# A change to a kernel

A Trainium2 kernel in Tile. Each change is traced through the code before it is run; then its result is given, and at the end why.

## The inputs

From the reference program:

~~~python
D_MODEL = 2048
BATCH = 1
SEQ = 512
DEPTH = 1
PLE_DIM = 256
RMS_EPS = 1e-6
N_HEADS = 16
QK_NOPE_DIM = 128
QK_ROPE_DIM = 64
V_HEAD_DIM = 128
QK_HEAD_DIM = QK_NOPE_DIM + QK_ROPE_DIM
Q_LORA_RANK = 768
KV_LORA_RANK = 512
ROPE_THETA = 10000.0
Q_BLOCK = 128
D_RNN = D_MODEL
RNN_BLOCKS = 16
RNN_BLOCK_DIM = D_RNN // RNN_BLOCKS
CONV_WIDTH = 4
LRU_C = 8.0
PEER_HEADS = 8
N_KEYS = 128
N_EXPERTS = N_KEYS * N_KEYS
PEER_QUERY_DIM = 256
PEER_HALF = PEER_QUERY_DIM // 2
PEER_TOPK = 16
PEER_CHUNK = 128
IN_SPLITS = (Q_LORA_RANK, KV_LORA_RANK, QK_ROPE_DIM, D_RNN, D_RNN, D_MODEL, D_MODEL)
IN_WIDTH = Q_LORA_RANK + KV_LORA_RANK + QK_ROPE_DIM + 2 * D_RNN + 2 * D_MODEL
kernel_name = 'hybrid_mla_rglru_peer_block'
~~~

The reference program's inputs, by name, type and shape:

~~~text
x: float32 [1, 512, 2048]
p: float32 [1, 1, 512, 256]
attn_norm: float32 [1, 2048]
w_in: float32 [1, 2048, 9536]
b_gate: float32 [1, 4096]
q_norm: float32 [1, 768]
w_uq: float32 [1, 768, 3072]
kv_norm: float32 [1, 512]
w_ukv: float32 [1, 512, 4096]
w_attn_o: float32 [1, 2048, 2048]
conv_w: float32 [1, 4, 2048]
conv_b: float32 [1, 2048]
w_rg_a: float32 [1, 16, 128, 128]
b_rg_a: float32 [1, 16, 128]
w_rg_x: float32 [1, 16, 128, 128]
b_rg_x: float32 [1, 16, 128]
lru_lambda: float32 [1, 2048]
w_rnn_o: float32 [1, 2048, 2048]
w_out: float32 [1, 2048, 2048]
ffn_norm: float32 [1, 2048]
w_peer_q: float32 [1, 2048, 2048]
peer_subkeys: float32 [1, 8, 2, 128, 128]
peer_u: float32 [1, 16384, 2048]
peer_v: float32 [1, 16384, 2048]
ple_norm: float32 [1, 2048]
w_ple_gate: float32 [1, 2048, 2048]
w_ple_proj: float32 [1, 256, 2048]
final_norm: float32 [2048]
~~~

## The kernel

This version passes the check below. Parts that the changes do not touch are left out, as marked.

~~~python
from collections import deque
import numpy as np
import concourse.bass as bass
from concourse import mybir
F32 = mybir.dt.float32
F32R = mybir.dt.float32r
I32 = mybir.dt.int32
U32 = mybir.dt.uint32
BF16 = mybir.dt.bfloat16
AF = mybir.ActivationFunctionType
OP = mybir.AluOpType
AX = mybir.AxisListType
PSUM = bass.MemoryType.PSUM
DRAM = bass.MemoryType.DRAM
T = 512
D = 2048
NB = 4
KD = D // 128
H = 16
EPS = 1e-6
# ... lines 21 to 34 stand in the diff
_COLS = {}
_off = 0
for _n, _k in (("attn_norm", 16), ("b_gate", 32), ("q_norm", 6), ("kv_norm", 4), ("conv_w", 64), ("conv_b", 16),
               ("b_rg_a", 16), ("b_rg_x", 16), ("lru_lambda", 16), ("ffn_norm", 16), ("ple_norm", 16),
               ("final_norm", 16)):
    _COLS[_n] = (_off, _k)
    _off += _k
NVEC = _off
def body(tc, A, dbg=None):
    nc = tc.nc
    with (
        tc.tile_pool(name="const", bufs=1) as cp,
        tc.tile_pool(name="gran", bufs=16) as gp,
        tc.tile_pool(name="wts", bufs=2) as wp,
        tc.tile_pool(name="work", bufs=2) as kp,
        tc.tile_pool(name="psum", bufs=2, space=PSUM) as pp,
        tc.tile_pool(name="scratch", bufs=1, space=DRAM) as dp,
        tc.manual_schedule(),
    ):
        Block(tc, A, dbg, cp, gp, wp, kp, pp, dp).run()
class Block:
    def __init__(self, tc, A, dbg, cp, gp, wp, kp, pp, dp):
        self.tc, self.nc, self.A, self.dbg = tc, tc.nc, A, dbg
        self.cp, self.gp, self.wp, self.kp, self.pp, self.dp = cp, gp, wp, kp, pp, dp
        self.bg = deque()
# ... lines 60 to 63 left out
    def gran(self, name, shape=(128, 4, T), dt=F32):
        return self.gp.tile(list(shape), dt, name=name, tag="g8")
    def work(self, name, shape=(128, T), dt=F32):
        return self.kp.tile(list(shape), dt, name=name, tag="w2", bufs=13)
# ... lines 68 to 71 left out
    def bank(self, name):
        return self.pp.tile([128, T], F32, name=name, tag=name, bufs={"acc": 3, "sc": 2, "tr": 2, "sm": 1}[name])
# ... lines 74 to 76 left out
        if self.dbg is not None and name in self.dbg:
            self.nc.sync.dma_start(self.dbg[name], ap)
    def col(self, name, k):
        return self.vec[:, _COLS[name][0] + k:_COLS[name][0] + k + 1]
    def split(self, hi, lo, src):
        self.nc.scalar.activation(hi, src, AF.Copy)
        self.nc.vector.tensor_tensor(lo, src, hi.bitcast(F32), OP.subtract)
    def split_gain(self, hi, lo, src, g):
        self.nc.scalar.activation(hi, src, AF.Copy, scale=g)
        self.nc.vector.scalar_tensor_tensor(lo, src, g, hi.bitcast(F32), op0=OP.mult, op1=OP.subtract)
# ... lines 87 to 89 left out
    def square_sum(self, acc, src, first, eng=None):
        nc = self.nc
        if first:
            nc.scalar.activation(acc, src, AF.Square)
        else:
            sq = self.work("sq")
            nc.scalar.activation(sq, src, AF.Square)
            (eng or nc.vector).tensor_tensor(acc, acc, sq, OP.add)
    def rstd(self, out, acc, dim):
        nc = self.nc
        ps = self.bank("sm")
        accs = acc if isinstance(acc, list) else [acc]
        for tb in range(NB):
            for i, a in enumerate(accs):
                nc.tensor.matmul(ps[:, tb:tb + 1], a[:, tb * 128:(tb + 1) * 128], self.ones[:, 0:1], start=i == 0,
                                 stop=i == len(accs) - 1)
        v = self.small("rv", (128, NB))
        nc.vector.tensor_scalar(v, ps[:, 0:NB], 1.0 / dim, EPS, OP.mult, OP.add)
        r = self.small("rr", (128, NB))
        nc.gpsimd.tensor_tensor(r, v, self.mhalf, OP.pow)
        yield 1.0
        dg = self.work("diag", (128, NB, 128))
        for tb in range(NB):
            nc.vector.tensor_scalar(dg[:, tb], self.ident, r[:, tb:tb + 1], None, op0=OP.mult)
        yield 1.0
        ps = self.bank("sm")
        for tb in range(NB):
            nc.tensor.matmul(ps[:, tb * 128:(tb + 1) * 128], self.ones, dg[:, tb], start=True, stop=True)
        R = self.work("R")
        nc.scalar.activation(R, ps, AF.Copy)
        out.append(R)
        yield 1.0
    def background(self, us):
        self.credit = min(self.credit + us, 4.0) if self.bg else 0.0
        while self.bg and self.credit > 0.0:
            try:
                self.credit -= next(self.bg[0])
            except StopIteration:
                self.bg.popleft()
    def drain(self, flush=True):
        if self.dbg is not None:
            print("drain", [getattr(b, "__name__", b) for b in self.bg], len(self.later))
        while self.bg or (flush and self.later):
            if flush:
                due, self.later = self.later, []
                for x in due:
                    x[1]()
            self.credit = 0.0
            self.background(4.0)
    def defer(self, quarters, fn):
        self.later.append([quarters, fn])
# ... lines 141 to 161 left out
    def split_hi(self, un):
# ... lines 163 to 165 left out
        self.nc.scalar.activation(un["hi"], un["raw"], AF.Copy)
    def split_lo(self, un):
        n = un.get("n", 2048)
        c = int(n * un.get("pool", 0.3))
        for eng, x in ((self.nc.gpsimd, slice(0, c)), (self.nc.vector, slice(c, n))):
            if x.stop > x.start:
                eng.tensor_tensor(un["lo"][:, x], un["raw"][:, x], un["hi"][:, x].bitcast(F32), OP.subtract)
    def run_units(self, units):
        nc = self.nc
        n = len(units)
        for u, un in enumerate(units):
            if u > 0 and "post" in units[u - 1]:
                units[u - 1]["post"]()
# ... lines 179 to 183 left out
            for s in range(4):
# ... lines 185 to 193 left out
                if "step" in un:
                    un["step"](s)
                self.quarter(un.get("bg", 6.0) / 4.0, un.get("rate", 1.0))
        if "post" in units[-1]:
            units[-1]["post"]()
    def proj_unit(self, w, src, post, K=KD, n=T, bank="acc", **kw):
        hold = {}
        def mms(hi, lo):
            ps = hold["ps"] = self.bank(bank)
            wk = kcols(hi, lo, K)
            return chunks(mm_list(ps[:, :n], [(wk[k], src(k)) for k in range(K)]))
        return dict(w=w, mms=mms, post=lambda: post(hold["ps"]), **kw)
    def run(self):
        nc, A = self.nc, self.A
# ... lines 208 to 214 left out
        self.iota = self.const("iota", (128, 128))
        xg = [self.gran("xg") for _ in range(4)]
        nc.sync.dma_start(self.vec, A["vecs"])
        self.load(units[0])
        for g in range(4):
            nc.sync.dma_start(xg[g], A["xT"][:, 4 * g:4 * g + 4])
        self.load(units[1])
        nc.sync.dma_start(self.ident, A["ident"])
        mtmp = self.work("mtmp", (128, 128))
        nc.sync.dma_start(mtmp, A["mask"])
        nc.sync.dma_start(self.iota, A["iota"])
# ... lines 226 to 233 left out
        for g in range(4):
            self.zh.append(self.gran("zh", dt=F32R))
            self.zl.append(self.gran("zl", dt=F32R))
            for j in range(4):
                self.split_gain(self.zh[g][:, j], self.zl[g][:, j], xg[g][:, j], self.col("attn_norm", 4 * g + j))
# ... lines 239 to 241 left out
            for x in {0: (0,), 1: (), 2: (1,), 3: (2, 3)}[g]:
                for j in range(4):
                    eng, acc = (nc.gpsimd, accs[0]) if j < 2 else (nc.vector, accs[1])
                    new = x == 0 and j % 2 == 0
                    sq = acc if new else self.work("sq")
                    if j == 0:
                        eng.tensor_tensor(sq, xg[x][:, j], xg[x][:, j], OP.mult)
                    else:
                        nc.scalar.activation(sq, xg[x][:, j], AF.Square)
                    if not new:
                        eng.tensor_tensor(acc, acc, sq, OP.add)
        nc.vector.tensor_copy(self.ident_r, self.ident)
        nc.vector.tensor_copy(self.mask_r, mtmp)
        self.R = []
        first = units[0].pop("post")
        stats = self.rstd(self.R, accs, D)
        for q in (5, 6, 7):
            self.defer(q, lambda: next(stats))
        self.defer(7, first)
        self.defer(14, lambda: self.bg.append(self.softplus()))
# ... lines 262 to 279 stand in the diff
        nc = self.nc
        lam = self.vec[:, _COLS["lru_lambda"][0]:_COLS["lru_lambda"][0] + 16]
        self.sp8, self.nsp8 = self.const("sp8", (128, 16)), self.const("nsp8", (128, 16))
        e, y, y2, s = (self.small(n, (128, 16)) for n in ("spe", "spy", "spy2", "sps"))
        nc.scalar.activation(e, lam, AF.Abs)
        nc.scalar.activation(e, e, AF.Exp, scale=-1.0)
        nc.vector.tensor_scalar(y, e, 2.0, None, op0=OP.add)
        nc.vector.reciprocal(y, y)
        nc.vector.tensor_tensor(y, e, y, OP.mult)
# ... lines 289 to 301 left out
    def mixer_units(self):
        nc, A = self.nc, self.A
# ... lines 304 to 312 left out
        lat_units.append(self.proj_unit(A["w_in"][42], self.zsrc, self.kr_post))
        lat_units += [self.lat_unit(0, m, 6, 32, "q_norm", 768) for m in range(6)]
        first = lat_units[0]
        def tables():
            self.rope_g = self.gran("rope_g", (128, 2, T))
            nc.sync.dma_start(self.rope_g[:, 0], A["rope_c"])
            nc.sync.dma_start(self.rope_g[:, 1], A["rope_s"])
            self.lat = [self.gran("lat", dt=F32R) for _ in range(5)]
        first["start"] = tables
        units += lat_units
        units += [self.proj_unit(A["w_in"][43 + m], self.zsrc, self.gate_post(m)) for m in range(32)]
        return units
    def xr_unit(self, grp, g, j):
        nc, A = self.nc, self.A
        m = 4 * g + j
        def post(ps):
# ... lines 329 to 331 left out
            nc.vector.tensor_tensor(xr, ps, self.R[0], OP.mult)
            x_ = grp["xc"][:, j]
            nc.vector.tensor_scalar(x_, xr, self.col("conv_w", 48 + m), self.col("conv_b", m), OP.mult, OP.add)
            for w in (2, 1, 0):
                nc.vector.scalar_tensor_tensor(x_[:, 3 - w:], xr[:, :T - 3 + w], self.col("conv_w", 16 * w + m),
# ... lines 337 to 339 left out
            nc.sync.dma_start(graw, A["w_rg"][m])
            self.defer(0, lambda: self.split(xh, xl, x_))
            def gates():
                gl = self.work("ghl", (128, 2, 256), F32R)
                self.split(gl[:, 0], gl[:, 1], graw)
                self.defer(0, lambda: products(gl))
            def products(gl):
                for q, (dst, b) in enumerate((("rg", "b_rg_a"), ("ig", "b_rg_x"))):
                    pg = self.bank("tr")
                    qs = slice(q * 128, (q + 1) * 128)
                    self.mm3(pg, [((gl[:, 0, qs], gl[:, 1, qs]), (xh, xl))])
                    nc.scalar.activation(grp[dst][:, j], pg, AF.Sigmoid, bias=self.col(b, m))
                if j == 3:
                    self.defer(0, lambda: self.bg.append(self.recurrence(grp, g)))
            self.defer(1, gates)
        return self.proj_unit(A["w_in"][m], self.zsrc, post)
    def yr_unit(self, grp, g, j):
        nc, A = self.nc, self.A
        def post(ps):
            if j == 0:
                grp["yr"] = self.gran("yr")
            nc.vector.tensor_tensor(grp["yr"][:, j], ps, self.R[0], OP.mult)
            if j == 3:
                self.bg.append(self.branch(grp, g))
        return self.proj_unit(A["w_in"][16 + 4 * g + j], self.zsrc, post)
# ... lines 365 to 386 left out
    def branch(self, grp, g):
# ... lines 388 to 394 left out
        self.defer(2, lambda: nc.sync.dma_start(self.y_d[g], yr))
# ... lines 396 to 398 left out
    def lat_unit(self, off, m, K, base, gname, dim):
        nc, A = self.nc, self.A
        def post(ps):
            if m == 0:
                self.lraw = [self.gran("lraw") for _ in range((K + 3) // 4)]
# ... lines 404 to 406 left out
            nc.vector.tensor_tensor(d, ps, self.R[0], OP.mult)
            self.square_sum(self.lsum, d, m == 0)
            if m == K - 1:
                Rl = []
                self.bg.append(self.rstd(Rl, self.lsum, dim))
                self.bg.append(norm(raw, Rl))
        def norm(raw, Rl):
            for k in range(K):
                d = raw[k // 4][:, k % 4]
                nc.vector.tensor_tensor(d, d, Rl[0], OP.mult)
                self.split_gain(self.lat_at(off + k), self.lat_at(10 + off + k), d, self.col(gname, k))
                yield 1.3
        return self.proj_unit(A["w_in"][base + m], self.zsrc, post)
    def rope(self, dst_h, dst_l, src):
# ... lines 421 to 424 left out
        def rest():
            nc.gpsimd.tensor_tensor(sw, sw, self.rope_g[:, 1], OP.mult)
            nc.vector.tensor_tensor(src, src, self.rope_g[:, 0], OP.mult)
            self.defer(0, lambda: rest2())
        def rest2():
            nc.vector.tensor_tensor(src, src, sw, OP.add)
            self.split(dst_h, dst_l, src)
        self.defer(1, rest)
    def kr_post(self, ps):
        self.kpe_h, self.kpe_l = self.work("kpe_h", dt=F32R), self.work("kpe_l", dt=F32R)
        t = self.work("t1")
        self.nc.vector.tensor_tensor(t, ps, self.R[0], OP.mult)
        self.defer(0, lambda: self.rope(self.kpe_h, self.kpe_l, t))
    def gate_post(self, m):
        nc = self.nc
        def post(ps):
            t = self.work("t1")
            nc.vector.tensor_tensor(t, ps, self.R[0], OP.mult)
            nc.scalar.activation(t, t, AF.Sigmoid, bias=self.col("b_gate", m))
            nc.scalar.dma_start(self.gates_d[m], t)
        return post
# ... lines 446 to 456 left out
    def unit_a(self, pair, hp):
        nc = self.nc
        hold = {}
        def mms(hi, lo):
            hold["r"], hold["q"] = self.bank("acc"), self.bank("acc")
# ... lines 462 to 464 left out
        def step(s):
            if s == 2:
                t = self.work("t1")
                nc.scalar.activation(t, hold["r"], AF.Copy)
                qr = pair["qr"] = self.gran("qr", (128, 2, T), F32R)
                self.rope(qr[:, 0], qr[:, 1], t)
        def post():
            qk = pair["qk0"] = self.gran("qk", (128, 4, T), F32R)
            self.split(qk[:, 0], qk[:, 1], hold["q"])
        return dict(w=self.A["w_uq"][hp][:, :1536], n=1536, mms=mms, post=post, step=step, rate=1.0)
    def unit_b(self, pair, hp):
        hold = {}
        def mms(hi, lo):
# ... lines 478 to 480 left out
            hold["k"] = [self.bank("acc"), self.bank("acc")]
# ... lines 482 to 484 left out
            for th in range(2):
                ps = hold["v"][th] = self.bank("acc" if th == 0 else "tr")
                for tb in (2 * th, 2 * th + 1):
                    pairs = []
                    for k in range(4):
                        ch, cl = self.ckv(k)
                        ts = slice(tb * 128, (tb + 1) * 128)
                        vs = slice(1024 + k * 256, 1280 + k * 256)
                        pairs.append(((ch[:, ts], cl[:, ts]), (hi[:, vs], lo[:, vs])))
                    lst = mm_list(ps[:, (tb % 2) * 256:(tb % 2 + 1) * 256], pairs)
                    if tb % 2 == 0:
# ... lines 496 to 499 left out
        def v_split(th):
            vv = pair["vv"]
            ps = hold["v"][th].rearrange("p (b n) -> p b n", b=2)
            self.split(vv[:, 0, 2 * th:2 * th + 2], vv[:, 1, 2 * th:2 * th + 2], ps)
        def step(s):
            if s == 1:
                self.split(pair["qk0"][:, 2], pair["qk0"][:, 3], hold["k"][0])
            if s == 2:
                qk = pair["qk1"] = self.gran("qk", (128, 4, T), F32R)
                self.split(qk[:, 2], qk[:, 3], hold["k"][1])
            if s == 3:
                v_split(0)
        def post():
            v_split(1)
            self.attn.append([0, self.attend(pair, hp, 0)])
        return dict(w=self.A["w_ukv"][hp], mms=mms, post=post, step=step, rate=1.5)
    def unit_c(self, pair, hp):
        def post(ps):
            self.split(pair["qk1"][:, 0], pair["qk1"][:, 1], ps)
            self.attn.append([0, self.attend(pair, hp, 1)])
        return self.proj_unit(self.A["w_uq"][hp][:, 1536:], self.cq, post, K=6, n=T, rate=0.5) | {"n": 768}
    def attend(self, pair, hp, j):
# ... lines 522 to 524 left out
        hb = slice(64 * j, 64 * j + 64)
        P = []
        pg = self.gran("pg", (128, 2048))
        def scores(i):
            n = (i + 1) * 128
            qs = slice(i * 128, n)
            ps = self.bank("sc")
# ... lines 532 to 537 left out
            for z, (o, a, b) in enumerate(mms):
# ... lines 539 to 550 left out
        def transposed(kb):
            ps = self.bank("tr")
# ... lines 553 to 557 left out
            self.split(ph[:, :n], pl[:, :n], ps[:, :n])
            return ph[:, :n], pl[:, :n]
        def values(kb, pt):
            vh, vl = (vv[:, x, kb, j * 128:(j + 1) * 128] for x in range(2))
            for z, (a, b) in enumerate(((vh, pt[0]), (vh, pt[1]), (vl, pt[0]))):
# ... lines 563 to 578 left out
        po = self.bank("sm")
# ... lines 580 to 594 left out
        nc.scalar.activation(t, po, AF.Copy)
        nc.scalar.dma_start(self.o_d[2 * hp + j], t)
    def out_units(self):
        nc, A = self.nc, self.A
        self.mix_d = self.dram("mix_d", (16, 128, T))
        self.h1_d = self.dram("h1_d", (128, 16, T))
        self.pp_d = self.dram("pp_d", (128, 16, T))
        Y, O, Mh = ([], []), ([], []), ([], [])
        M, self.h1 = [], []
        hsum, self.R2 = [], []
# ... lines 605 to 611 left out
        def y_split():
            for k in range(KD):
                t = self.work("yt")
                nc.sync.dma_start(t, self.y_d[k // 4][:, k % 4])
                self.split(*grow(Y, k, "yhl"), t)
        def o_split():
            for k in range(KD):
# ... lines 619 to 621 left out
                self.split(*grow(O, k, "ohl"), t)
                yield 4.0
        def m_split(ks):
            for k in ks:
                self.split(*grow(Mh, k, "mhl"), M[k // 4][:, k % 4])
        def rnn_unit(m):
            hold = {}
            def start():
                if m == 0:
                    y_split()
                if m == 3:
                    self.bg.append(o_split())
                hold["g"] = self.work("gt")
                nc.sync.dma_start(hold["g"], self.gates_d[16 + m])
            def post(ps):
                g = hold["g"]
                nc.vector.tensor_tensor(g, ps, g, OP.mult)
                self.defer(1, lambda: nc.sync.dma_start(self.mix_d[m], g))
            return self.proj_unit(A["w_rnn_o"][m], lambda k: pair_at(Y, k), post, start=start)
        def attn_unit(m):
            hold = {}
            def start():
                if m == 0:
                    self.drain()
# ... lines 646 to 650 left out
            def post(ps):
# ... lines 652 to 656 left out
            return self.proj_unit(A["w_attn_o"][m], lambda k: pair_at(O, k), post, start=start)
        def out_unit(m):
            def start():
                if m % 4 == 0:
                    self.h1.append(self.gran("h1"))
                    nc.sync.dma_start(self.h1[-1], A["xT"][:, m:m + 4])
                if m == 12:
                    pr = self.gran("pr", (128, 2, T))
                    self.psp = self.gran("psp", (128, 4, T), F32R)
                    nc.sync.dma_start(pr, A["pT"])
                    self.defer(6, lambda: self.split(self.psp[:, 0:2], self.psp[:, 2:4], pr))
            def post(ps):
# ... lines 669 to 672 left out
                self.square_sum(hsum[0], d, m == 0)
                if m % 4 == 3:
                    g = m // 4
                    self.dump("h1_%d" % g, self.h1[g])
                    self.defer(1, lambda: nc.sync.dma_start(self.h1_d[:, 4 * g:4 * g + 4], self.h1[g]))
                if m == 15:
                    self.bg.append(self.rstd(self.R2, hsum[0], D))
                    self.bg.append(self.make_z2())
            return self.proj_unit(A["w_out"][m], lambda k: pair_at(Mh, k), post, start=start)
        def pp_unit(half):
            hold = []
            def mms(hi, lo):
                parts = []
                for j in range(8):
                    w = kcols(hi[:, 256 * j:256 * j + 256], lo[:, 256 * j:256 * j + 256], 2)
                    ps = self.bank("acc") if j % 4 < 3 else self.bank("tr")
                    hold.append(ps)
                    lst = mm_list(ps, [(w[k], (self.psp[:, k], self.psp[:, 2 + k])) for k in range(2)])
                    parts.append(lst)
                return [parts[0] + parts[1], parts[2] + parts[3], parts[4] + parts[5], parts[6] + parts[7]]
# ... lines 693 to 702 stand in the diff
    def make_z2(self):
        nc = self.nc
# ... lines 705 to 711 stand in the diff
            nc.scalar.activation(self.z2(k)[0], d, AF.Copy, scale=self.col("ffn_norm", k))
        def low(k):
            zh, zl = self.z2(k)
            nc.vector.scalar_tensor_tensor(zl, self.h1[k // 4][:, k % 4], self.col("ffn_norm", k), zh.bitcast(F32),
                                           op0=OP.mult, op1=OP.subtract)
        for k in range(KD + 1):
            if k < KD:
                normed(k)
            if k > 0:
                low(k - 1)
            yield 1.1
# ... lines 723 to 729 stand in the diff
    def peer_units(self):
        nc, A = self.nc, self.A
        self.S = []
        units = [self.q_unit(m) for m in range(16)]
        ng = 128 // EG
        nl = E0 // EG
        self.g_d = self.dram("g_d", (ng, 128, TD // TG, EG, TG))
        self.a_d = self.dram("a_d", (nl, 128, EG, TD))
        self.wcur, self.nxt, self.accs, self.sums = {}, {}, [], []
        self.h2, self.eh, self.el, self.av, self.xn, self.slotT = [], [], [], [], [], []
        lag = [self.u_unit(i2) for i2 in range(E0)]
        def begin_bg():
# ... lines 742 to 748 stand in the diff
                units += [self.u_unit(g * EG + e) for e in range(EG)]
            units += [self.v_unit(g, c) for c in range(4)]
        return units
    def top16(self, vals, ov, oi):
        nc = self.nc
        n = vals.shape[1]
        c = 0.09 + n / 960.0
        alt = self.work("alt", (128, 256))[:, :n]
        nc.vector.max(ov[:, 0:8], vals)
# ... lines 758 to 763 left out
    def route(self, m):
# ... lines 765 to 772 left out
        for tb in range(NB):
            yield from self.top16(self.S[m // 4][:, m % 4, tb * 128:(tb + 1) * 128], tops[:, tb, m], topi[:, tb, m])
            if m % 2:
                cand = self.work("cand", (128, 16, 16))
                nc.vector.tensor_tensor(cand, tops[:, tb, m - 1].unsqueeze(2).to_broadcast([128, 16, 16]),
                                        tops[:, tb, m].unsqueeze(1).to_broadcast([128, 16, 16]), OP.add)
                yield 0.35
                yield from self.top16(cand.rearrange("p a b -> p (a b)"), self.best[:, tb, m // 2],
                                      self.bidx[:, tb, m // 2])
    def q_unit(self, m):
        nc = self.nc
        def post(ps):
            qh, ql = self.work("th", dt=F32R), self.work("tl", dt=F32R)
            self.split(qh, ql, ps)
            self.defer(0, lambda: scores(qh, ql))
        def scores(qh, ql):
            ps = self.bank("tr")
            for tb in range(NB):
                ts = slice(tb * 128, (tb + 1) * 128)
                ms = slice(m * 128, (m + 1) * 128)
                self.mm3(ps[:, ts], [((qh[:, ts], ql[:, ts]), (self.kh[:, ms], self.kl[:, ms]))])
            if m % 4 == 0:
# ... lines 795 to 801 stand in the diff
        for q in range(4):
            ps = self.bank("sm")
            for j in range(4):
                zh, zl = self.z2(4 * q + j)
                nc.tensor.matmul(ps[:, j * 128:(j + 1) * 128], zh[:, :128], self.ident_r, start=True, stop=False)
                nc.tensor.matmul(ps[:, j * 128:(j + 1) * 128], zl[:, :128], self.ident_r, start=False, stop=True)
            nc.scalar.activation(self.xn[0][:, q * 512:(q + 1) * 512], ps, AF.Copy)
            yield 0.5
    def lookup(self, tb):
        nc = self.nc
        if tb == 0:
            self.ix0, self.gat0 = self.small("ix0", (128, 128), I32), self.small("gat0", (128, 128))
        half = self.work("half", (128, 2, 128), U32)
        b2 = self.bidx[:, tb].rearrange("p h s -> p (h s)")
        nc.vector.tensor_scalar(half[:, 0], b2, 4, None, op0=OP.logical_shift_right)
        nc.vector.tensor_scalar(half[:, 1], b2, 15, None, op0=OP.bitwise_and)
        halff = self.work("halff", (128, 2, 128))
        nc.vector.tensor_copy(halff, half)
        topf = self.work("topf", (128, 8, 2, 16))
        nc.vector.tensor_copy(topf.rearrange("p h c k -> p (h c k)"), self.topi[:, tb].rearrange("p m k -> p (m k)"))
        ei = self.work("ei", (128, 2, 8, 16))
        yield 1.0
        for c in range(2):
            eq = self.gran("eq", (128, 8, 16, 16))
            nc.vector.tensor_tensor(
                eq.rearrange("p h s k -> p (h s) k"),
                halff[:, c].unsqueeze(2).to_broadcast([128, 128, 16]),
                self.iota[:, 0:16].unsqueeze(1).to_broadcast([128, 128, 16]), OP.is_equal)
            yield 2.2
            nc.vector.tensor_tensor(eq, eq, topf[:, :, c].unsqueeze(2).to_broadcast([128, 8, 16, 16]), OP.mult)
# ... lines 832 to 835 left out
        gf = self.gat0 if tb == 0 else self.work("gt", (128, 128))
        gt = gf.rearrange("p (h s) -> p h s", h=8)
        best = self.best[:, tb]
        nc.vector.tensor_tensor(gt, best, best[:, :, 0:1].to_broadcast([128, 8, 16]), OP.subtract)
# ... lines 840 to 842 left out
        nc.vector.tensor_reduce(gs, gt, AX.X, OP.add)
        nc.vector.reciprocal(gs, gs)
        nc.vector.tensor_tensor(gt, gt, gs.unsqueeze(2).to_broadcast([128, 8, 16]), OP.mult)
        yield 0.6
        if tb == 0:
            ef = self.work("ef", (128, 128))
            nc.vector.scalar_tensor_tensor(ef, e2[:, 0], 128.0, e2[:, 1], op0=OP.mult, op1=OP.add)
            nc.vector.tensor_copy(self.ix0, ef)
            self.dump("idx0", self.ix0)
            self.dump("gat0", gf)
# ... lines 853 to 876 stand in the diff
            if b < TD // 4:
                wait.append(hots(4 * b))
            if b >= 2:
                at, bt = wait.popleft()
                t0 = 4 * (b - 2)
# ... lines 882 to 901 stand in the diff
        av, xn = self.av[0], self.xn[0]
        dots, act, steps, rows = {}, {}, [], {}
        for g in range(128 // GS + 1):
            if g < 128 // GS:
                steps += [("u", s) for s in range(g * GS, (g + 1) * GS)]
            if g > 0:
                steps += [("v", s) for s in range((g - 1) * GS, g * GS)]
        n = 0
        for m, (kind, s) in enumerate(steps):
            while n < len(steps) and n - m < self.nrow:
                rows[n] = self.gran("row", (128, D))
                nc.gpsimd.indirect_dma_start(out=rows[n], out_offset=None, in_=self.A["peer_" + steps[n][0]],
# ... lines 914 to 934 left out
    def residual0(self):
        nc = self.nc
        for q in range(4):
            ps = self.bank("sm")
# ... lines 939 to 941 left out
            d = self.h2[q][:, :, :128]
            nc.vector.tensor_tensor(d, ps.rearrange("p (j t) -> p j t", j=4), d, OP.add)
            yield 0.6
            for j in range(4):
                d = self.h2[q][:, j, 128:]
                nc.vector.tensor_tensor(d, self.yacc(4 * q + j), d, OP.add)
                yield 0.5
    def last_add(self, k, ps):
        d = self.h2[k // 4][:, k % 4, 128:]
        self.nc.vector.tensor_tensor(d, ps, d, OP.add)
    def residual(self, k):
# ... lines 953 to 958 left out
        d = self.h2[k // 4][:, k % 4]
        self.split_gain(self.eh[-1][:, k % 4], self.el[-1][:, k % 4], d, self.col("ple_norm", k))
        self.square_sum(self.sums[0], d, k == 0, eng=nc.gpsimd)
    def yacc(self, d):
        if not self.accs:
            self.accs = [self.gran("yacc", (128, 5, TD)) for _ in range(3)] + [self.work("yacc15", (128, 1, TD))]
        return self.accs[d // 5][:, d % 5]
    def w_tile(self, t, e):
        hi, lo = self.work("wh", (128, TD), F32R), self.work("wl", (128, TD), F32R)
        self.split(hi, lo, t)
        self.wcur[e] = (hi, lo)
    def u_unit(self, i2):
        nc = self.nc
        hold = {}
        lag = i2 < E0
        def start():
            if not lag:
                gt = hold["gt"] = self.work("gtile", (128, TD))
                nc.sync.dma_start(gt.rearrange("p (c t) -> p c t", t=TG), self.g_d[i2 // EG, :, :, i2 % EG])
            if i2 == 128 - EG + 1:
                self.drain()
                for q in range(4):
                    self.h2.append(self.gran("h2"))
                    nc.sync.dma_start(self.h2[q], self.h1_d[:, 4 * q:4 * q + 4])
                self.bg.append(self.residual0())
        def post(ps):
            t = self.work("ga", (128, TD))
            nc.scalar.activation(t, ps[:, :TD], AF.Gelu_apprx_tanh)
            if lag:
                nc.scalar.dma_start(self.a_d[i2 // EG, :, i2 % EG], t)
            else:
                self.gate(t, hold["gt"])
                self.w_tile(t, i2 % EG)
        return self.proj_unit(self.A["u_t"][i2], lambda k: self.z2(k, 128), post, n=TD, bank="tr", start=start,
                              bg=BG_LAG if lag else BG_U, pool=1 if lag else POOL) | {"n": 2048}
    def fetch_gates(self, g, es):
        for e in es:
            gt = self.work("gtile", (128, TD))
            self.nc.sync.dma_start(gt.rearrange("p (c t) -> p c t", t=TG), self.g_d[g, :, :, e])
            self.nxt[g, e] = gt
    def fetch_acts(self, g):
        ta = self.gran("acts", (128, EG, TD))
        self.nc.sync.dma_start(ta, self.a_d[g])
        self.nxt[g] = [ta[:, e] for e in range(EG)]
    def gate(self, t, gt):
        self.nc.vector.tensor_tensor(t, t, gt, OP.mult)
    def gate_lagging(self, g):
        for e in range(EG):
            self.gate(self.nxt[g][e], self.nxt.pop((g, e)))
    def v_unit(self, g, c):
        nc = self.nc
        hold = {}
        nl, last = E0 // EG, 128 // EG - 1
        def mms(hi, lo):
            out = []
            hold["ps"] = [self.bank("acc" if d < 3 else "sc") for d in range(4)]
            order = [(d, e) for d in range(4) for e in range(EG)]
            if c == 0:
                order = [(d, e) for e in range(EG) for d in range(2)] + order[8:]
            for d, e in order:
                vs = slice(e * 512 + d * 128, e * 512 + (d + 1) * 128)
                wh, wl = self.wcur[e]
                out += [[hold["ps"][d][:, :TD], a, b, False, False]
                        for a, b in ((hi[:, vs], wh), (hi[:, vs], wl), (lo[:, vs], wh))]
                out[-3][3] = e == 0
                out[-1][4] = e == EG - 1
            return chunks(out)
        def add(d):
            k = 4 * c + d
            if g == last:
                self.last_add(k, hold["ps"][d][:, :TD])
                return
            y = self.yacc(k)
            if g == 0:
                nc.scalar.activation(y, hold["ps"][d][:, :TD], AF.Copy)
            else:
                nc.vector.tensor_tensor(y, hold["ps"][d][:, :TD], y, OP.add)
        def step(s):
            if s > 0:
                add(s - 1)
            if g == last and 4 * c + s >= 2:
                self.residual(4 * c + s - 2)
            if g + 1 < nl:
                if s == 2 and c in (0, 1):
                    self.fetch_gates(g + 1, (2 * c, 2 * c + 1))
                if s >= 2 and c == 3:
# ... lines 1045 to 1056 stand in the diff
            if g == nl:
                self.nrow = NROW
            if g < nl and c == 0:
                for e in (2, 3):
                    self.w_tile(self.nxt[g][e], e)
                self.nxt.pop(g)
            if g + 1 < nl:
                if c == 1:
                    self.fetch_acts(g + 1)
                if c == 3:
                    self.gate_lagging(g + 1)
            if g == last and c == 0:
                self.drain()
        def post():
# ... lines 1071 to 1074 left out
        return dict(w=self.A["v_t"][g, c], mms=mms, post=post, step=step, start=start, bg=BG_V0[c] if g < nl else BG_V,
                    pool=POOL)
    def ple_units(self):
        nc = self.nc
        self.Rp, self.fsum = [], []
        def e_unit(m):
            hold = {}
            def start():
                hold["pp"] = self.work("ppt")
                nc.sync.dma_start(hold["pp"], self.pp_d[:, m])
                if m == 0:
                    self.defer(2, lambda: self.bg.append(self.rstd(self.Rp, self.sums[0], D)))
            def post(ps):
                if m == 0:
                    self.drain()
                    self.fsum.append(self.work("ssum"))
                t = self.work("t1")
                nc.vector.tensor_tensor(t, ps, self.Rp[0], OP.mult)
                nc.scalar.activation(t, t, AF.Sigmoid)
                nc.vector.tensor_tensor(t, hold["pp"], t, OP.mult)
                d = self.h2[m // 4][:, m % 4]
# ... lines 1096 to 1102 stand in the diff
def mm_list(ps, pairs):
    out = []
    for (ah, al), (bh, bl) in pairs:
        out += [[ps, ah, bh, False, False], [ps, ah, bl, False, False], [ps, al, bh, False, False]]
    out[0][3] = True
    out[-1][4] = True
    return out
def chunks(lst, n=4):
    q = (len(lst) + n - 1) // n
    return [lst[i * q:(i + 1) * q] for i in range(n)]
def kcols(hi, lo, K):
    return [(hi[:, k * 128:(k + 1) * 128], lo[:, k * 128:(k + 1) * 128]) for k in range(K)]
def _cols_to_tiles(w, order):
    K = w.shape[0] // 128
# ... lines 1117 to 1123 left out
def layouts(inp):
# ... lines 1125 to 1137 left out
    tiles = []
# ... lines 1139 to 1144 left out
    tiles = []
# ... lines 1146 to 1153 left out
    for n in ("w_attn_o", "w_rnn_o", "w_out", "w_peer_q", "w_ple_gate"):
# ... lines 1155 to 1164 left out
    for n in _COLS:
        v = a[n] if n == "final_norm" else a[n][0]
# ... lines 1167 to 1169 left out
    half = 32
    inv = (np.float32(1.0) / (np.float32(10000.0) ** (np.arange(half, dtype=np.float32) / np.float32(half)))).astype(np.float32)
# ... lines 1172 to 1177 left out
    o["iota"] = np.ascontiguousarray(np.broadcast_to(r(128).astype(np.float32), (128, 128)))
    return o
def kernel(**inputs):
# ... lines 1181 to 1192 left out
    return np.ascontiguousarray(out.transpose(2, 1, 0)).reshape(1, T, D)
~~~

## The check

Each version is built for the chip and then run in the instruction-level simulator with its race detector on. The run must end, and the outputs must be finite and agree with the reference within bounds. A version can fail by a data race, a semaphore race, a deadlock, NaN or inf, wrong values, a read of memory that it has not written, or a refusal by the build. The simulator fills memory that was never written with NaN and refuses most reads of bytes that still belong to an earlier tile. Tile gives a tile its slot at its first write; tiles of one tag take their slots in the order in which the code first writes them, while other ready work may be reordered; a deadlock over slots is found when the kernel is built. The race detector takes semaphore waits and drains, with what follows from them, as order. Queue order serves between TensorE's matmuls and transposes, except in the row-tile case below; on another engine it does not order a compute instruction's write after an earlier compute instruction's read, whatever the distance. It also counts as data races, when nothing orders them, two engines on one PSUM bank and 32-partition quadrant, reads included; two matmuls from different row tiles of one tiling mode into one bank and quadrant; and two Pool instructions in which different Q7 cores both read or both write the same 16 partitions, the cores being counted from each operand's start partition. A wait on an engine's compute instruction covers its earlier compute instructions. Most reads of SBUF or PSUM bytes last written under another tensor's name are refused, padding included.

## Change 1, to the kernel above

~~~diff
--- before.py
+++ after.py
@@ -21,14 +21,15 @@
 NEG = -1.0e30
 TD = 384
 EG = 4
-E0 = 48
+E0 = 44
 TG = 128
 NI = 16
 GS = 8
 POOL = 0.375
+ST = 2
 NROW = 3
 BG_Q = 8.5
-BG_LAG = 7.0
+BG_LAG = 8.0
 BG_U = 3.2
 BG_V = 3.0
 BG_V0 = (2.0, 3.4, 3.4, 0.0)
@@ -262,18 +263,20 @@
         self.run_units(units)
         nc = self.nc
         R = []
-        for _ in self.rstd(R, self.fsum[0], D):
+        for _ in self.rstd(R, self.fsum, D):
             pass
-        for g in range(4):
-            for j in range(4):
-                d = self.h2[g][:, j]
-                gcol = self.col("final_norm", 4 * g + j)
-                if j == 3:
+        for g in range(8):
+            for j in range(2):
+                k = 2 * g + j
+                d = self.h2[k // 4][:, k % 4]
+                gcol = self.col("final_norm", k)
+                if k % 4 == 3:
                     nc.scalar.activation(d, d, AF.Copy, scale=gcol)
                     nc.gpsimd.tensor_tensor(d, d, R[0], OP.mult)
                 else:
                     nc.vector.scalar_tensor_tensor(d, d, gcol, R[0], op0=OP.mult, op1=OP.mult)
-            nc.sync.dma_start(A["out"][:, 4 * g:4 * g + 4], self.h2[g])
+            eng = nc.sync if g % 2 else nc.scalar
+            eng.dma_start(A["out"][:, 2 * g:2 * g + 2], self.h2[g // 2][:, 2 * (g % 2):2 * (g % 2) + 2])
     def zsrc(self, k):
         return self.zh[k // 4][:, k % 4], self.zl[k // 4][:, k % 4]
     def softplus(self):
@@ -693,10 +696,10 @@
             def evac(j):
                 t = self.work("pp")
                 nc.scalar.activation(t, hold[j], AF.Copy)
-                nc.scalar.dma_start(self.pp_d[:, 8 * half + j], t)
+                nc.sync.dma_start(self.pp_d[:, 8 * half + j], t)
             def step(s):
-                evac(2 * s)
-                evac(2 * s + 1)
+                for j in (2 * s, 2 * s + 1):
+                    self.defer(0, lambda j=j: evac(j))
             return dict(w=A["w_ple_proj"][half], mms=mms, step=step, bg=12.0)
         return ([rnn_unit(m) for m in range(16)] + [attn_unit(m) for m in range(16)]
                 + [out_unit(m) for m in range(16)] + [pp_unit(0), pp_unit(1)])
@@ -705,7 +708,7 @@
         self.z = ([], [])
         def normed(k):
             d = self.h1[k // 4][:, k % 4]
-            (nc.gpsimd if k % 3 == 2 else nc.vector).tensor_tensor(d, d, self.R2[0], OP.mult)
+            (nc.gpsimd if k % 2 else nc.vector).tensor_tensor(d, d, self.R2[0], OP.mult)
             if k % 4 == 0:
                 self.z[0].append(self.gran("z2h", dt=F32R))
                 self.z[1].append(self.gran("z2l", dt=F32R))
@@ -723,7 +726,9 @@
         self.kh, self.kl = self.gran("kh", (128, 2048), F32R), self.gran("kl", (128, 2048), F32R)
         kraw = self.gran("kraw", (128, 2048))
         nc.sync.dma_start(kraw, self.A["subkeys"])
-        self.split(self.kh, self.kl, kraw)
+        nc.scalar.activation(self.kh, kraw, AF.Copy)
+        for eng, x in ((nc.gpsimd, slice(0, 768)), (nc.vector, slice(768, 2048))):
+            eng.tensor_tensor(self.kl[:, x], kraw[:, x], self.kh[:, x].bitcast(F32), OP.subtract)
         yield 2.3
     def z2(self, k, lo=0):
         return self.z[0][k // 4][:, k % 4, lo:], self.z[1][k // 4][:, k % 4, lo:]
@@ -742,7 +747,13 @@
             for tb in range(NB):
                 self.bg.append(self.lookup(tb))
             self.bg.append(self.gate_matrix())
+        def first_gated(s):
+            if s == 1:
+                self.gate_lagging(0)
+            if s >= 2:
+                self.w_tile(self.nxt[0][s - 2], s - 2)
         lag[2]["start"] = begin_bg
+        lag[-1]["step"] = first_gated
         units += lag
         for g in range(ng):
             if g >= nl:
@@ -795,7 +806,7 @@
                 self.S.append(self.gran("S"))
             nc.scalar.activation(self.S[-1][:, m % 4], ps, AF.Copy)
             self.defer(0, lambda: self.bg.append(self.route(m)))
-        return self.proj_unit(self.A["w_peer_q"][m], self.z2, post, bg=BG_Q, pool=m > 1)
+        return self.proj_unit(self.A["w_peer_q"][m], self.z2, post, bg=BG_Q, pool=1 if m > 1 else 0.4)
     def make_xn(self):
         nc = self.nc
         self.xn.append(self.gran("xn", (128, D)))
@@ -853,24 +864,34 @@
             yield 0.4
         else:
             if tb == 1:
-                self.slotT = [self.work("slot%d" % c, (128, TD)) for c in range(3)]
+                self.slotT = self.work("sloti", (128, 2, TD), BF16)
+                self.slotg = [self.work("slotg", (128, 2, TD), BF16), self.work("slotg3", (128, 1, TD), BF16)]
             ps = self.bank("sm")
             for c, src in enumerate((e2[:, 0], e2[:, 1], gf)):
                 nc.tensor.transpose(ps[:, c * 128:(c + 1) * 128], src, self.ident)
-            for c in range(3):
-                nc.scalar.activation(self.slotT[c][:, (tb - 1) * 128:tb * 128], ps[:, c * 128:(c + 1) * 128], AF.Copy)
-            yield 0.5
+            ts = slice((tb - 1) * 128, tb * 128)
+            nc.scalar.activation(self.slotT[:, :, ts], ps[:, :256].rearrange("p (c t) -> p c t", c=2), AF.Copy)
+            g1, g2, g3 = self.slotg[0][:, 0, ts], self.slotg[0][:, 1, ts], self.slotg[1][:, 0, ts]
+            rest = self.work("rest", (128, 128))
+            nc.scalar.activation(g1, ps[:, 256:384], AF.Copy)
+            nc.vector.tensor_tensor(rest, ps[:, 256:384], g1, OP.subtract)
+            nc.vector.tensor_copy(g2, rest)
+            nc.vector.tensor_tensor(g3, rest, g2, OP.subtract)
+            yield 1.1
     def gate_matrix(self):
         nc = self.nc
-        sl = self.slotT
+        iota = self.work("iota_b", (128, 128, 4), BF16)
+        nc.vector.tensor_copy(iota, self.iota.unsqueeze(2).to_broadcast([128, 128, 4]))
         def hots(t0):
-            at, bt = self.work("at", (128, 4, 128)), self.work("bt", (128, 4, 128))
-            nc.vector.tensor_tensor(at, self.iota.unsqueeze(1).to_broadcast([128, 4, 128]),
-                                    sl[0][:, t0:t0 + 4].unsqueeze(2).to_broadcast([128, 4, 128]), OP.is_equal)
-            for k in range(4):
-                nc.vector.tensor_scalar(bt[:, k], self.iota, sl[1][:, t0 + k:t0 + k + 1], sl[2][:, t0 + k:t0 + k + 1],
-                                        OP.is_equal, OP.mult)
-            return at, bt
+            def over(x):
+                return x[:, t0:t0 + 4].unsqueeze(1).to_broadcast([128, 128, 4])
+            hot, part = self.work("hot", (128, 2, 128, 4), BF16), self.work("part", (128, 2, 128, 4), BF16)
+            for c in range(2):
+                nc.vector.tensor_tensor(hot[:, c], iota, over(self.slotT[:, c]), OP.is_equal)
+            for c in range(2):
+                nc.vector.tensor_tensor(part[:, c], hot[:, 1], over(self.slotg[0][:, c]), OP.mult)
+            nc.vector.tensor_tensor(hot[:, 1], hot[:, 1], over(self.slotg[1][:, 0]), OP.mult)
+            return hot[:, 0], (part[:, 0], part[:, 1], hot[:, 1])
         wait = deque()
         stage = []
         for b in range(TD // 4 + 2):
@@ -882,20 +903,29 @@
                 tc_, ti = t0 // TG, t0 % TG
                 if ti == 0:
                     stage = [self.gran("stage", (128, NI, TG)) for _ in range(128 // NI)]
-                ps = self.bank("sc").rearrange("p (k n) -> p k n", k=4)
+                ps = self.bank("acc").rearrange("p (k n) -> p k n", k=4)
                 for k in range(4):
-                    nc.tensor.matmul(ps[:, k], at[:, k], bt[:, k], start=True, stop=True)
+                    for i, b_ in enumerate(bt):
+                        nc.tensor.matmul(ps[:, k], at[:, :, k], b_[:, :, k], start=i == 0, stop=i == 2)
                 for q, sg in enumerate(stage):
                     nc.scalar.activation(sg.rearrange("p i t -> p t i")[:, ti:ti + 4],
                                          ps[:, :, q * NI:(q + 1) * NI], AF.Copy)
                 if ti == TG - 4:
                     for q, sg in enumerate(stage):
-                        self.defer(2 * q, lambda q=q, sg=sg, tc_=tc_: nc.scalar.dma_start(
-                            self.g_d[q * NI // EG:(q + 1) * NI // EG, :, tc_].rearrange("g p e t -> p g (e t)"),
-                            sg.rearrange("p (g e) t -> p g (e t)", e=EG)))
+                        self.defer(ST * q, self.store_gates(q, sg, tc_))
                     if tc_ < TD // TG - 1:
                         yield 32.0
             yield 1.7
+    def store_gates(self, q, sg, tc_):
+        def run():
+            self.nc.scalar.dma_start(self.g_d[q * NI // EG:(q + 1) * NI // EG, :, tc_].rearrange("g p e t -> p g (e t)"),
+                                     sg.rearrange("p (g e) t -> p g (e t)", e=EG))
+            if q == 0 and tc_ == TD // TG - 1:
+                self.defer(3, first)
+        def first():
+            self.fetch_gates(0, range(EG))
+            self.fetch_acts(0)
+        return run
     def gathered(self):
         nc = self.nc
         self.av.append(self.gran("av", (128, D)))
@@ -1045,12 +1075,6 @@
                     self.w_tile(self.nxt[g + 1][s - 2], s - 2)
         def start():
             if g == 0 and c == 0:
-                self.drain(False)
-                self.fetch_gates(0, range(EG))
-                self.fetch_acts(0)
-                self.gate_lagging(0)
-                for e in (0, 1):
-                    self.w_tile(self.nxt[0][e], e)
                 self.nrow = NROW - 1
                 self.bg.append(self.make_xn())
                 self.bg.append(self.gathered())
@@ -1096,7 +1120,9 @@
                 if m % 4 == 0:
                     self.dump("h2_%d" % (m // 4), self.h2[m // 4])
                 nc.vector.tensor_tensor(d, d, t, OP.add)
-                self.square_sum(self.fsum[0], d, m == 0)
+                if m == 15:
+                    self.fsum.append(self.work("sq"))
+                self.square_sum(self.fsum[-1], d, m in (0, 15))
             return self.proj_unit(self.A["w_ple_gate"][m],
                                   lambda k: (self.eh[k // 4][:, k % 4], self.el[k // 4][:, k % 4]), post, start=start)
         return [e_unit(m) for m in range(16)]
~~~

### Trace

1. The diff in order:
 - `E0` 48 to 44, `BG_LAG` 7 to 8, new `ST = 2`.
 - The final `rstd` takes the list `self.fsum`; the output goes out as 8 two-column stores on scalar and sync.
 - `evac` of `pp_unit` is deferred and its store moves to sync (banks `acc`, `tr`, tag `w2`).
 - `normed` alternates GpSimd and Vector; `kl` is split at column 768.
 - `first_gated` becomes the step of the last lagging unit (`nxt`, `wcur`).
 - `q_unit` changes `pool`.
 - `lookup` writes BF16 `sloti`, `slotg`, `slotg3`, plus `rest` (tag `w2`).
 - `gate_matrix` uses BF16 `iota_b`, `hot`, `part`, bank `acc` instead of `sc`, and three matmuls per token.
 - `store_gates` issues the stage stores and schedules `first`.
 - The block with `drain(False)`, the first fetches and two `w_tile` calls leaves `v_unit.start`.
 - `fsum` gains a second tile at m = 15.

2. `E0 = 44` gives nl = 11, `a_d` of 11 groups, and lag units 0..43. Writes reach `a_d[43//4 = 10, :, 3]`; reads cover `fetch_acts(0..10)`. Groups 11..31 get fresh `u_unit`s with i2 from 44. The limits agree.

3. Tail: does every term reach the final sum? m = 0 starts `fsum[0]`, 1..14 add there, and m = 15 appends a tile and squares into it with `first` true. `rstd` runs two matmuls per column, start at i = 0 and stop at i = 1. All 16 terms are counted and both tiles are written before they are read. For outputs, g = 0 covers k = 0,1 from `h2[0][:, 0:2]`; g = 5 covers 10,11 from `h2[2][:, 2:4]`; g = 7 covers 14,15. Slices and shapes match.

4. `pp_unit`: can a bank be wanted before its delayed evacuation is issued? Per half the `acc` banks go to j = 0,1,2,4,5,6 and `tr` to 3,7. Part 2 (j = 4,5) reuses the banks of j = 0,1, whose `evac` was deferred at s = 0. The body of `quarter` is left out, but with zero delay the call falls in the quarter after step 0 or, at latest, after step 1, ahead of part 2. Part 3 wants the bank of j = 2, deferred at s = 1. In the next half, j = 0,1 reuse the banks of j = 4,5, deferred at s = 2. `j=j` binds the index. This closes.

5. `make_z2`: ScalarE writes all of `kh`; GpSimd writes `kl` 0..767 and Vector 768..2047. All operands are in SBUF, and `split_lo` has the same form. `pool=1` gives c = 2048 and an empty Vector slice, which `x.stop > x.start` skips; 0.4 gives c = 819.

6. `lookup`: each `sloti` row is 2·384·2 = 1536 bytes, under the tag's 2048. Columns 0..383 are filled by tb = 1,2,3. Indices up to 127 are exact in BF16. The gate is g1 = bf16(g), rest = g − g1, g2 = bf16(rest), g3 = bf16(rest − g2), which leaves about 24 bits. Scalar and Vector both read the `sm` bank. The Trainium skill's PSUM page says two engines' reads on one bank and quadrant collide; here Vector's subtract reads `g1`, which ScalarE writes in the last of its reads, so it must wait for that instruction. The outputs are in SBUF, so the four-byte PSUM write rule does not apply.

7. `hots`: `hot` is 2·128·4·2 = 2048 bytes, `part` the same, `iota_b` 1024. `over` makes [128,128,4], matching `hot[:, c]`. `part` reads `hot[:, 1]` before the in-place product with g3, which uses identical input and output addresses; Tile supplies the write-after-read wait. The matmul takes `at[:, :, k]`, 128 columns with step 4, and `b_[:, :, k]`. Both are BF16 into fp32 PSUM, with start at i = 0 and stop at i = 2. A start for k = 1 clears bits of the whole bank, but the k = 0 group is already complete and its data stays. Since the hot rows are 0 or 1, the three products add up to the gate.

8. Tag `w2` has 13 slots. Three pairs live at once make 6; `sloti`, `slotg`, `slotg3`, `iota_b` make 4; the total is 10, leaving 3 for `ga`. The old code held 3 + 6. No `wh` or `wl` tile exists until the last lag unit. After the final pair is used, four `gtile`, one `ga` and four `wh`/`wl` tiles make 9. In `lookup`, the printed temporaries plus the three slot tiles and `rest` come to about 10. The `acc` banks are free, because lag units use `tr` and `v_unit`s start later.

9. Stage buffers: 8 `g8` slots for z2 plus 8 stages equal 16. At 8.0 per unit, a quarter earns 2.0, so `yield 32.0` lasts 16 quarters, while the last store waits 2·7 = 14. The next eight stages are first written after those stores are issued. `fetch_acts(0)` comes at least 3 quarters after the q = 0 store, so that stage's slot is free for `acts`.

10. Does `first` run before `first_gated` pops `nxt`? The removed `drain(False)` used to force completion. Now `gate_lagging(0)` runs at s = 1 of unit 43, with only pacing behind it. From unit 2 the units up to 42 supply about 41·8 = 328. `gate_matrix` costs 98·1.7 + 64 = 231. Four lookups, with some lines left out, cost near 17 each, about 69. That makes 300 and leaves about 28 for the routes still queued. A route pair costs, on the printed `c`, roughly 17 against 2·8.5 supplied, so the backlog is a unit or few. `first` then runs at least 3 quarters after the q = 0 store. The estimate fits, though the margin rests on unseen yields.

11. If it fits, is the data right? `first` reads `g_d[0]` after the q = 0 stores of tc 0,1,2 and `a_d[0]` after lag units 0..3 stored it; both are traced earlier, so Tile orders them. s = 1 gates all four tiles, s = 2,3 make `wcur[0]` and `wcur[1]`, and `start` of v_unit (0,0) makes 2 and 3 and then pops `nxt[0]`. Every `wcur` entry exists before the first value matmul.

12. Stages still held when `make_xn` starts: at least six quarters after the first store, q = 0..3 are issued, so at most four remain. 8 + 1 `acts` + `xn` + `av` + 4 = 15, under 16; the slack in step 10 lowers it further.

13. Nothing certain was found. The riskiest new access is the undrained `nxt` read in `first_gated`, closed by pacing with `BG_LAG = 8.0` and `self.defer(3, first)`. Should the pacing miss, the build would stop on a missing key. The forecast is a pass.

Verdict before the run: it passes the check (chance of passing: 75 in 100).

### Result

The version passed the check.

## Why change 1 passed

A near version deadlocked:

~~~text
DeadlockException: Deadlock detected!
Tile stage_15879 (needed by I-15892, InstActivation from kernel.py::897) is waiting for a slot of tag 'g8' of pool 'gran' (bufs=16); all of that tag's slots are held by stage_14515, stage_15872, stage_15873, stage_15874, stage_15875, stage_15876, stage_15877, stage_15878, z2h_11596, z2h_11628, z2h_11660, z2h_11724, z2l_11597, z2l_11629, z2l_11661, z2l_11725.
Tile wraw_16099 (needed by I-16100, InstDMACopy from kernel.py::162) is waiting for a slot of tag 'wraw' (without tag= or offset=, a tile's tag is its name) of pool 'wts' (bufs=2); all of that tag's slots are held by wraw_15833, wraw_15961.
[cut]
~~~

From that version to this one (the hunks that bear on the fault; 10 others are left out):

~~~diff
--- before.py
+++ after.py
@@ -22,13 +22,13 @@
 TD = 384
 EG = 4
-E0 = 48
+E0 = 44
 TG = 128
 NI = 16
 GS = 8
 POOL = 0.375
-ST = 3
+ST = 2
 NROW = 3
 BG_Q = 8.5
-BG_LAG = 7.0
+BG_LAG = 8.0
 BG_U = 3.2
 BG_V = 3.0
~~~

The easiest place to break was the `g8` tag. Its 16 slots hold the eight z2 tiles plus one set of eight stages, so each new stage needs the slot of an old stage whose deferred store has been issued. That store is set by `self.defer(ST * q, self.store_gates(q, sg, tc_))`, against `yield 32.0` and the `yield 1.7` after it.

The near version shows the failure. The holders are eight z2h/z2l tiles, seven new stages (stage_15872 to stage_15878) and one old one, stage_14515; the eighth new stage, stage_15879, waits. With `ST = 3` the q = 7 store is due after 21 quarters. `BG_LAG = 7.0` earns 1.75 per quarter, so 33.7 of credit lasts about 19.3: q = 6 (18) is issued, q = 7 is not. Under the manual schedule its store then sits behind the activation that waits for the slot. That the one old stage is the q = 7 one is likely, from the count.

Here `ST = 2` makes the last delay 14 quarters, and `BG_LAG = 8.0` earns 2.0, so the next set comes after about 16.9. The margin is positive. The rule, that a tile gets its slot at first write and must wait for release, comes from the check's text and the message; the numbers come from the code, with the body of `quarter` unprinted.

On a chip. No chip run of this version is shown, and a pass in the simulator leaves that open.

The trace in hindsight. Step 9 decided it: eight z2 tiles and eight stages make 16, and the last store at 14 quarters precedes the next set. It leaves out the `yield 1.7` that follows, which only moves the next set to about 16.9 quarters and so widens the margin.

Step 10's totals recount (98·1.7 + 64 = 230.6; 41·8 = 328), but the route and lookup costs rest on left-out lines. The pass settles that `first` ran before `gate_lagging(0)`. Step 8's lookup count rests on left-out lines too. Step 12 leaves out the `yacc` and `row` tiles that follow soon after; the pass settles that the slots sufficed. Step 4 guessed at the unprinted `quarter`.

To carry over. When a change retimes deferred stores that free pool slots, compare the last store's delay in quarters with the credit the generator must earn before it writes the next set of tiles, and count the tag's slots at that moment.
